# A change to a kernel

A Trainium2 kernel in raw Bass. Each change is traced through the code before it is run; then its result is given, and at the end why.

## The inputs

From the reference program:

~~~python
D_MODEL = 1024
BATCH = 1
SEQ = 256
DEPTH = 2
N_HEADS = 8
QK_NOPE_DIM = 64
QK_ROPE_DIM = 32
V_HEAD_DIM = 64
Q_LORA_RANK = 384
KV_LORA_RANK = 256
ROPE_THETA = 10000.0
Q_BLOCK = 128
CONV_CHANNELS = 512
CONV_WIDTH = 31
POOL_WINDOWS = (2, 4, 8, 16)
POOL_GROUPS = 4
POOL_CHANNELS = 512
POOL_GROUP_DIM = POOL_CHANNELS // POOL_GROUPS
N_BRANCHES = 3
D_FF = -(-8 * D_MODEL // (3 * 256)) * 256
EPS = 1e-6
IN_WIDTHS = (Q_LORA_RANK, KV_LORA_RANK, QK_ROPE_DIM, 2 * CONV_CHANNELS, POOL_CHANNELS, N_BRANCHES * D_MODEL)
D_IN = sum(IN_WIDTHS)
kernel_name = "hybrid_mla_conformer_pool_gated_block"
_drawn_inputs = setup_inputs
def setup_inputs(seed: int = 0) -> dict:
    key = jax.random.key(seed)
    ks = jax.random.split(key, 32)
    L, D = DEPTH, D_MODEL
    def dense(k, shape, fan_in):
        return jax.random.normal(k, shape, jnp.float32) * fan_in ** -0.5
    def gain(k, shape):
        return 1.0 + 0.02 * jax.random.normal(k, shape, jnp.float32)
    x = jax.random.normal(ks[0], (BATCH, SEQ, D), jnp.float32)
    offsets = jax.random.randint(ks[1], (BATCH, 1), 0, 4096, dtype=jnp.int32)
    positions = offsets + jnp.arange(SEQ, dtype=jnp.int32)[None, :]
    return {
        "x": x,
        "positions": positions,
        "mix_norm_pre": gain(ks[2], (L, D)),
        "w_in": dense(ks[3], (L, D, D_IN), D),
        "q_norm": gain(ks[4], (L, Q_LORA_RANK)),
        "w_uq": dense(ks[5], (L, Q_LORA_RANK, N_HEADS * (QK_NOPE_DIM + QK_ROPE_DIM)), Q_LORA_RANK),
        "kv_norm": gain(ks[6], (L, KV_LORA_RANK)),
        "w_uk": dense(ks[7], (L, KV_LORA_RANK, N_HEADS * QK_NOPE_DIM), KV_LORA_RANK),
        "w_uv": dense(ks[8], (L, KV_LORA_RANK, N_HEADS * V_HEAD_DIM), KV_LORA_RANK),
        "w_attn_o": dense(ks[9], (L, N_HEADS * V_HEAD_DIM, D), N_HEADS * V_HEAD_DIM),
        "conv_w": dense(ks[10], (L, CONV_WIDTH, CONV_CHANNELS), CONV_WIDTH),
        "conv_b": 0.02 * jax.random.normal(ks[11], (L, CONV_CHANNELS), jnp.float32),
        "conv_ln_g": gain(ks[12], (L, CONV_CHANNELS)),
        "conv_ln_b": 0.02 * jax.random.normal(ks[13], (L, CONV_CHANNELS), jnp.float32),
        "w_conv_o": dense(ks[14], (L, CONV_CHANNELS, D), CONV_CHANNELS),
        "pool_w": dense(ks[15], (L, POOL_GROUPS, POOL_GROUP_DIM, POOL_GROUP_DIM), POOL_GROUP_DIM),
        "pool_scale": 1.0 + 0.1 * jax.random.normal(ks[16], (L, POOL_CHANNELS), jnp.float32),
        "w_pool_o": dense(ks[17], (L, POOL_CHANNELS, D), POOL_CHANNELS),
        "w_mix_o": dense(ks[18], (L, D, D), D),
        "mix_norm_post": gain(ks[19], (L, D)),
        "ffn_norm_pre": gain(ks[20], (L, D)),
        "w_gate": dense(ks[21], (L, D, D_FF), D),
        "w_up": dense(ks[22], (L, D, D_FF), D),
        "w_down": dense(ks[23], (L, D_FF, D), D_FF),
        "ffn_norm_post": gain(ks[24], (L, D)),
    }
def setup_inputs(seed=0):
    import zlib
    import numpy as np
    out = dict(_drawn_inputs(seed))
    spreads = {}
    factors = {'q_norm': 8.0,
     'kv_norm': 8.0,
     'conv_ln_g': 12.088,
     'conv_ln_b': 21.094,
     'ffn_norm_post': 3.576,
     'pool_scale': 3.719}
    for name, (base, spread) in spreads.items():
        noise = np.random.default_rng([zlib.crc32(name.encode()), seed]).standard_normal(out[name].shape)
        drawn = base * np.exp(spread * noise) if base else spread * noise
        out[name] = __import__('jax').numpy.asarray(drawn.astype(out[name].dtype))
    for name, factor in factors.items():
        out[name] = (out[name] * factor).astype(out[name].dtype)
    return out
~~~

## The kernel

This version passes the check below. Parts that the changes do not touch are left out, as marked.

~~~python
from contextlib import ExitStack
import concourse.bass as bass
import numpy as np
from concourse import mybir
F32 = mybir.dt.float32
F32R = mybir.dt.float32r
I32 = mybir.dt.int32
ALU = mybir.AluOpType
ACT = mybir.ActivationFunctionType
AX_X = mybir.AxisListType.X
P = 128
LAYERS, SEQ, D = 2, 256, 1024
TOK = SEQ // P
KD = D // P
HEADS, NOPE, ROPE, VDIM = 8, 64, 32, 64
QK = NOPE + ROPE
HR = ROPE // 2
Q_RANK, KV_RANK = 384, 256
CONV, TAPS = 512, 31
# ... lines 20 to 22 left out
FT = D_FF // P
# ... lines 24 to 29 left out
WU = 1024
RING = 4
(U_G, U_A, U_CQ, U_CKV, U_Q, U_POOL, U_K, U_V, U_MT, U_GATE, U_POOLO, U_ATTNO, U_CONVO, U_MIX, U_FFN,
 U_LAST, U_DOWN, UNITS) = (0, 4, 8, 12, 16, 19, 23, 24, 25, 26, 50, 54, 58, 62, 70, 110, 114, 136)
# ... lines 34 to 55 left out
    before = PAIR[pair][:PAIR[pair].index(use)]
# ... lines 57 to 59 left out
    return len([u for u in upto if pair == 0 or u not in WIDE])
TP = (["X0", "X1", "X2", "X3", "HC0", "HC1", "CQ0", "CQ1", "CKV0", "CKV1", "Q0", "Q1", "Q2", "Q3", "MT0", "MT1",
       "K0", "K1", "K2", "K3", "P0", "P1", "P2", "P3", "O0", "P4", "P5", "P6", "P7", "O1",
# ... lines 63 to 69 stand in the diff
TP_FULL = (tp_fulls(T_USES - 2), tp_fulls(T_USES - 1))
M_Q, M_D, M_S, M_STAT = 0, 1, 2, 6
M_USES = 7
R_X, R_CQ, R_CKV, R_MIX, R_F, R_DOWN, NSTAT = 0, 2, 4, 6, 8, 10, 12
STAT_WIDTH = [D, D, Q_RANK, Q_RANK, KV_RANK, KV_RANK, D, D, D, D, D, D]
# ... lines 75 to 82 stand in the diff
def after_gate(i):
    half = i // 2
    if i % 2 == 0:
        return (half - 1 if 0 <= half - 1 < STEPS else None, half - 2 if 0 <= half - 2 < STEPS else None, None)
    return None, None, half - 2 if 0 <= half - 2 < STEPS else None
# ... lines 88 to 97 left out
def build(nc, W, par_d, const_d, gain_d, x_d, pos_d, out_d):
    with ExitStack() as ctx:
        def sb(name, shape, dt=F32):
            return ctx.enter_context(nc.sbuf_tensor(name, shape, dt))
        def sem(name):
            return ctx.enter_context(nc.semaphore(name))
        raw = sb("raw", [P, RING, WU])
        w_hi = sb("w_hi", [P, RING, WU], F32R)
        w_lo = sb("w_lo", [P, RING, WU], F32R)
# ... lines 107 to 109 left out
        hT_hi = sb("hT_hi", [P, FT, SEQ], F32R)
        hT_lo = sb("hT_lo", [P, FT, SEQ], F32R)
# ... lines 112 to 115 left out
        hc = sb("hc", [P, TOK, CONV])
        sg = sb("sg", [P, TOK, 512])
        u_sb = sb("u_sb", [P, TOK, 512])
# ... lines 119 to 122 left out
        gates = sb("gates", [P, TOK, 3 * D])
# ... lines 124 to 126 left out
        ident_r = sb("ident_r", [P, P], F32R)
        mask_r = sb("mask_r", [P, SEQ], F32R)
# ... lines 129 to 138 left out
        half = sb("half", [P, 1])
# ... lines 140 to 143 left out
        q_sb, k_sb = qk[:, 0], qk[:, 1]
        qk_flat = qk[:, :, :, :].rearrange("p a t n -> p (a t n)")
        probs = qk_flat[:, 0:1024].rearrange("p (b i n) -> p b i n", b=2, i=2)
# ... lines 147 to 152 stand in the diff
        hid = u_sb
        ident = const[:, K_ID:K_ID + P]
        ones = const[:, K_ONE:K_ONE + P]
        mask = const[:, K_MASK:K_MASK + P]
        acc = ctx.enter_context(nc.psum_tensor("acc", [P, 4, 512], F32))
        tp = ctx.enter_context(nc.psum_tensor("tp", [P, 2, 512], F32))
        misc = ctx.enter_context(nc.psum_tensor("misc", [P, 2, 512], F32))
        raw_in = [sem(f"raw_in{s}") for s in range(RING)]
        hi_done = sem("hi_done")
        lo_done = sem("lo_done")
        pool_lo = sem("pool_lo")
        unit_used = sem("unit_used")
        full = [sem(f"full{b}") for b in range(2)]
        free = [sem(f"free{b}") for b in range(4)]
        tp_full = [sem(f"tp_full{b}") for b in range(2)]
        tp_free = [sem(f"tp_free{b}") for b in range(2)]
        tp_hi = sem("tp_hi")
# ... lines 170 to 176 stand in the diff
        setup = sem("setup")
        ang_ready = sem("ang_ready")
        tables = sem("tables")
        half_set = sem("half_set")
        rhalf_done = sem("rhalf_done")
        mask_in = sem("mask_in")
# ... lines 183 to 214 left out
        def tokens(t):
            return slice(t * P, (t + 1) * P)
        def split3(ap, a):
            return ap.rearrange("p (a b) -> p a b", a=a)
        def f(ap):
            return ap.bitcast(F32)
        def lo_ready(eng, g):
            eng.wait_ge(pool_lo if on_pool(g) else lo_done, lo_count(g))
        def acc_full(eng, l, b, use):
# ... lines 224 to 228 left out
            else:
                eng.wait_ge(unit_used, l * UNITS + LAST_UNIT[pair][use] + 1)
        def acc_freed(eng, l, b, use):
            eng.wait_ge(free[b], l * FREED + freed(b // 2, use) + 1)
        def tp_filled(eng, l, n):
            if TP[n] == "MT1":
                eng.wait_ge(unit_used, l * UNITS + U_MT + 1)
            else:
                eng.wait_ge(tp_full[n % 2], l * TP_FULL[n % 2] + tp_fulls(n))
        def tp_emptied(eng, l, n):
            eng.wait_ge(tp_free[n % 2], l * (T_USES // 2) + n // 2 + 1)
        def hi_stored(eng, l, n):
            eng.wait_ge(tp_hi, l * len(HI_OF) + HI_OF.index(TP[n]) + 1)
        def misc_emptied(eng, l, b, use):
            eng.wait_ge(misc_free[b], l * M_USES + use + 1)
# ... lines 244 to 248 left out
        def _(sp):
            sp.dma_start(x[:, 0, :], x_d[0:P, :]).then_inc(x_in[0], 16)
            sp.dma_start(const[:, 0:K_ONE], const_d[:, 0:K_ONE]).then_inc(const_in, 16)
            sp.dma_start(par[:, :, :], par_d).then_inc(const_in, 16)
            sp.dma_start(pos_i[:, :], pos_d).then_inc(const_in, 16)
# ... lines 254 to 260 stand in the diff
                if l or n:
                    sp.wait_ge(yg_done, l * 8 + n * 4)
                sp.dma_start(gain[:, :], gain_d[l * 2 + n:l * 2 + n + 1, :].to_broadcast((P, D))
                             ).then_inc(gain_in, 16)
            for l in range(LAYERS):
                for u in range(UNITS):
                    load(l, u, unit_width(u))
# ... lines 268 to 271 left out
            for t in range(TOK):
                for h in range(2):
                    sp.wait_ge(x_ready[t], 4 * (LAYERS - 1) + 3 + h)
                    k = slice(512 * h, 512 * (h + 1))
                    sp.dma_start(out_d[t * P:(t + 1) * P, k], x[:, t, k]).then_inc(stored, 16)
            sp.wait_ge(stored, 16 * 2 * TOK)
        @block.tensor
        def _(pe):
            def mm3(out, a_hi, a_lo, b_hi, b_lo, start, stop):
                pe.matmul(out, a_hi, b_hi, start=start, stop=False)
                pe.matmul(out, a_hi, b_lo, start=False, stop=False)
                return pe.matmul(out, a_lo, b_hi, start=False, stop=stop)
            XT, HT = (xT_hi, xT_lo), (hT_hi, hT_lo)
            def tok_mm(g, t, kts, width, banks, srcT, first, last):
                s_hi, s_lo = srcT
                s = g % RING
                for i, kt in enumerate(kts):
                    for j, b in enumerate(banks):
                        c = (i * len(banks) + j) * width
                        mm = mm3(b, s_hi[:, kt, tokens(t)], s_lo[:, kt, tokens(t)],
# ... lines 292 to 294 left out
            for l in range(LAYERS):
# ... lines 296 to 306 left out
                def tp_wait(n):
                    if l * (T_USES // 2) + n // 2:
                        pe.wait_ge(tp_free[n % 2], l * (T_USES // 2) + n // 2)
                def misc_wait(b, use):
                    if l * M_USES + use:
                        pe.wait_ge(misc_free[b], l * M_USES + use)
                def col_group(u0, n, per, width, pair, use, srcT, kt0=0, beside=None, after=None, mid=None):
                    for i in range(n):
                        if beside:
                            beside(i)
                        unit_ready(u0 + i)
                        for t in range(TOK):
                            b = 2 * pair + t
                            if i == 0:
                                bank_free(b, use)
                            if t == 1 and i == n - 1 and mid:
                                mid()
                            kts = [kt0 + i * per + k for k in range(per)]
                            mm = tok_mm(base + u0 + i, t, kts, width, [acc[:, b, 0:width]], srcT,
                                        kt0, kt0 + n * per - 1)
                            if t == 1:
                                mm.then_inc(unit_used, 1)
                            elif i == n - 1:
                                mm.then_inc(full[pair], 1)
                        if after:
                            after(i)
                def transposes(n, blocks):
                    b = n % 2
                    tp_wait(n)
                    for i, (src, rows) in enumerate(blocks):
                        mm = pe.transpose(tp[0:rows, b, i * P:(i + 1) * P], src, ident)
                    mm.then_inc(tp_full[b], 1)
                def x_transposes(l, name, t):
                    for h in range(2):
# ... lines 341 to 346 left out
                        if n // 2:
                            pe.wait_ge(tp_free[b], n // 2)
                        for k in range(4):
                            mm = pe.transpose(tp[:, b, k * P:(k + 1) * P],
                                              x[:, t, (4 * h + k) * P:(4 * h + k + 1) * P], ident)
                        mm.then_inc(tp_full[b], 1)
                def first_group(u0, name, use):
                    for t in range(TOK):
# ... lines 355 to 357 left out
                        for i in range(4):
# ... lines 359 to 362 left out
                            mm = tok_mm(base + u0 + i, t, [2 * i, 2 * i + 1], 512, [acc[:, t, :]], XT, 0, KD - 1)
                            if t == 1:
                                mm.then_inc(unit_used, 1)
                            elif i == 3:
                                mm.then_inc(full[0], 1)
                def wide_group(u0, n, use, srcT, waits, ahead=None):
                    def one(i, t):
# ... lines 370 to 372 left out
                        mm = tok_mm(base + u0 + i, t, [i], 512, [acc[:, 2 * t, :], acc[:, 2 * t + 1, :]],
                                    srcT, 0, n - 1)
                        if t == 1:
                            mm.then_inc(unit_used, 1)
                        elif i == n - 1:
                            mm.then_inc(full[0], 1)
# ... lines 379 to 387 left out
                if l == 0:
                    x_transposes(0, "X", 0)
# ... lines 390 to 396 stand in the diff
                col_group(U_CQ, 4, 2, Q_RANK, 0, "CQ", XT, beside=hc_transposes)
                def cq_transposes(i):
                    if i == 2:
                        for t in range(TOK):
                            acc_freed(pe, l, t, "CQ")
                            transposes(TPN["CQ0"] + t, [(cq[:, t, c * P:(c + 1) * P], P) for c in range(3)])
                col_group(U_CKV, 4, 2, CKV_W, 1, "CKV", XT, beside=cq_transposes)
                for i in range(3):
                    unit_ready(U_Q + i)
                    for t in range(TOK):
# ... lines 407 to 410 left out
                        mm = tok_mm(base + U_Q + i, t, [i], 384, [acc[:, t, 0:384], misc[:, t, 0:384]], HT, 0, 2)
                        if t == 1:
                            mm.then_inc(unit_used, 1)
                        elif i == 2:
                            mm.then_inc(full[0], 1)
# ... lines 416 to 431 left out
                if l == 0:
                    pe.wait_ge(late_in, 16)
                for h in range(2):
                    misc_wait(h, M_D)
                    for g in range(2 * h, 2 * h + 2):
# ... lines 437 to 440 left out
                        mm = pe.matmul(misc[:, h, c + P:c + SEQ], u_sb[:, 1, g * P:(g + 1) * P],
                                       band[:, SEQ:BANDW], start=False, stop=True)
                    mm.then_inc(misc_full[h], 1)
                q_transposes(1)
                col_group(U_V, 1, 2, 512, 1, "V", HT, kt0=H_CKV)
                unit_ready(U_MT)
                for h in range(2):
                    misc_emptied(pe, l, h, M_D)
                    n = TPN["MT0"] + h
# ... lines 450 to 458 stand in the diff
                    if hh == 0:
                        pe.wait_ge(k_roped, l + 1)
                        pe.wait_ge(k_nope, l * TOK + (t + 1))
                    transposes(TPN["K0"] + n, [(k_sb[:, t, h * QK:(h + 1) * QK], QK)
                                               for h in range(4 * hh, 4 * hh + 4)])
                def scores(n):
                    hp, t = n // 2, n % 2
                    keys = (t + 1) * P
                    if n == 0 or n == 4:
                        for k in range(2):
                            tp_emptied(pe, l, TPN["K0"] + n // 2 + k)
                    if l == 0 and n == 0:
                        pe.wait_ge(mask_in, 1)
                    misc_wait(n % 2, M_S + n // 2)
                    pe.matmul(split3(misc[:, n % 2, 0:2 * keys], 2), ident_r[:, :],
                              mask_r[:, SEQ - keys:SEQ].unsqueeze(1).to_broadcast((P, 2, keys)),
# ... lines 475 to 484 stand in the diff
                    pe.wait_ge(exp_done, l * STEPS + (n + 1))
                    transposes(TPN[f"P{n}"], [(probs[:, n % 2, i, k * P:(k + 1) * P], P)
                                              for i in range(2) for k in range(t + 1)])
                def weighted_values(n):
                    hp, t = n // 2, n % 2
                    tp_emptied(pe, l, TPN[f"P{n}"])
                    for i in range(2):
                        h = 2 * hp + i
                        for k in range(t + 1):
                            mm = pe.matmul(misc[:, n % 2, i * VDIM:(i + 1) * VDIM],
                                           pT[:, n % 2, i * (t + 1) + k, :],
                                           v_sb[:, k, h * VDIM:(h + 1) * VDIM], start=k == 0, stop=k == t)
                    mm.then_inc(pv_done, 1)
# ... lines 498 to 523 left out
                def norm_variance():
                    pe.wait_ge(csum_done, l * 4 + 4)
                    misc_wait(1, M_STAT)
                    for t in range(TOK):
                        mm = pe.matmul(misc[:, 1, t:t + 1], csum[:, 1, tokens(t)], ones[:, 0:1],
                                       start=True, stop=True)
                    mm.then_inc(misc_full[1], 1)
                def norm_spread():
                    pe.wait_ge(diag_done, l * TOK + TOK)
                    pe.matmul(misc[:, 1, 0:SEQ], ones, diag[:, :], start=True, stop=True
                              ).then_inc(spread, 1)
                def pool_beside(i):
# ... lines 536 to 547 stand in the diff
                def merged_transposes(h):
                    for t in range(TOK):
                        pe.wait_ge(merged, l * 4 + (2 * h + t + 1))
# ... lines 551 to 558 stand in the diff
                col_group(U_CONVO + 2, 2, 2, 512, 1, "CONVO", HT, kt0=H_CONV, mid=lambda: merged_transposes(0))
                def mix_waits(i):
                    if i == 2:
                        merged_transposes(1)
                    if i % 4 == 0:
                        tp_emptied(pe, l, TPN["M0"] + i // 2)
                        tp_emptied(pe, l, TPN["M0"] + i // 2 + 1)
# ... lines 566 to 585 left out
                wide_group(U_DOWN, FT, "DOWN", HT, down_waits,
                           (lambda: x_transposes(l + 1, "X", 0)) if l + 1 < LAYERS else None)
        @block.scalar
        def _(act):
            act.dma_start(x[:, 1, :], x_d[P:2 * P, :]).then_inc(x_in[1], 16)
            act.preload_act_table(ACT.Sigmoid)
            for l in range(LAYERS):
                base = l * UNITS
                def hi(u):
                    g = base + u
                    s, width = g % RING, unit_width(u)
# ... lines 597 to 602 stand in the diff
                    ins.then_inc(hi_done, 1)
                def his(first, last):
                    for u in range(first, last):
                        hi(u)
# ... lines 607 to 622 left out
                def hi_T(name, dst, by=1.0):
                    n = TPN[name]
                    tp_filled(act, l, n)
                    w = dst.shape[1] * dst.shape[2]
                    act.activation(dst, split3(tp[0:dst.shape[0], n % 2, 0:w], dst.shape[1]), ACT.Copy, scale=by
                                   ).then_inc(tp_hi, 1)
# ... lines 629 to 659 left out
                his(4, 6)
                bank(0, "G")
                act.activation(sg[:, 0, :], acc[:, 0, :], ACT.Sigmoid, scale=stat(R_X)).then_inc(free[0], 1)
# ... lines 663 to 670 stand in the diff
                    n = TPN["HC0"] + t
# ... lines 672 to 678 stand in the diff
                                   scale=rstd(l, R_X + t)).then_inc(free[t], 1)
                his(16, 17)
                for t in range(TOK):
                    acc_freed(act, l, t, "CQ")
                    square(R_CQ + t, cq[:, t, 0:Q_RANK])
                for t in range(TOK):
                    hi_T(f"CQ{t}", hT_hi[:, H_CQ:H_CQ + 3, tokens(t)])
                his(17, 20)
                for t in range(TOK):
                    bank(2 + t, "CKV")
                    act.activation(cq[:, t, Q_RANK:Q_RANK + CKV_W], acc[:, 2 + t, 0:CKV_W], ACT.Copy,
                                   scale=rstd(l, R_X + t)).then_inc(free[2 + t], 1)
# ... lines 691 to 694 left out
                for t in range(TOK):
                    hi_T(f"CKV{t}", hT_hi[:, H_CKV:H_CKV + 2, tokens(t)])
                if l == 0:
                    act.wait_ge(ang_ready, 1)
                    act.activation(sin2[:, :, 0:HR], ang[:, 4], ACT.Sin, scale=-1.0)
                    act.activation(sin2[:, :, HR:ROPE], ang[:, 4], ACT.Sin)
# ... lines 701 to 710 stand in the diff
                    for t in range(TOK):
                        bank(t, "Q")
                        src, done = ((acc, free), (misc, misc_free))[half_]
                        act.activation(q_sb[:, t, 384 * half_:384 * (half_ + 1)], src[:, t, 0:384], ACT.Copy,
                                       scale=stat(R_CQ + t)).then_inc(done[t], 1)
                his(23, 27)
                for t in range(TOK):
# ... lines 718 to 727 stand in the diff
                    act.activation(k_sb[:, t, :].rearrange("p (h d) -> p h d", h=HEADS)[:, :, 0:NOPE],
                                   acc[:, t, :].rearrange("p (h d) -> p h d", h=HEADS), ACT.Copy,
                                   scale=stat(R_CKV + t)).then_inc(k_nope, 1)
                    act.wait_ge(k_nope, l * TOK + (t + 1))
# ... lines 732 to 740 stand in the diff
                    act.activation(v_sb[:, t, :], acc[:, 2 + t, :], ACT.Copy,
                                   scale=rstd(l, R_CKV + t)).then_inc(free[2 + t], 1)
# ... lines 743 to 748 stand in the diff
                def conv_silu():
                    act.wait_ge(scaled_done, l + 1)
                    for c in range(CT):
                        act.activation(sq[:, c, :], xc[:, c, :], ACT.Silu, scale=par[:, l, C_LG + c:C_LG + c + 1],
                                       bias=par[:, l, C_LB + c:C_LB + c + 1]).then_inc(csilu, 1)
                    act.wait_ge(csilu, l * CT + CT)
                    act.activation(hT_hi[:, H_CONV:H_CONV + CT, :], sq[:, :, :], ACT.Copy).then_inc(conv_hi, 1)
                def store_p(m):
# ... lines 757 to 761 left out
                    act.activation(pT[:, m % 2, 0:blocks, :], split3(tp[:, n % 2, 0:blocks * P], blocks),
                                   ACT.Copy).then_inc(tp_free[n % 2], 1)
                def exponentials(n):
                    keys = (n % 2 + 1) * P
# ... lines 766 to 771 left out
                for i in range(GATES):
# ... lines 773 to 776 left out
                    if i % 4 == 3:
                        pair, branch, h = j % 2, j // 2, j % 2
                        for t in range(TOK):
                            bank(2 * pair + t, f"GATE{j}")
                            act.activation(gates[:, t, branch * D + 512 * h:branch * D + 512 * (h + 1)],
                                           acc[:, 2 * pair + t, :], ACT.Tanh,
                                           scale=rhalf[:, l * TOK + t:l * TOK + t + 1]
# ... lines 784 to 791 stand in the diff
                    s_n, p_n, _ = after_gate(i)
                    if p_n is not None:
# ... lines 794 to 805 stand in the diff
                for t in range(TOK):
                    hi_T(f"M{2 + t}", xT_hi[:, 4:8, tokens(t)], 0.5)
                his(68, 70)
                entry(U_FFN, "F", R_F, "MIX", l, R_MIX, l * 4 + 2)
                his(74, 78)
# ... lines 811 to 841 left out
        def _(dve):
            dve.memset(hcT[:, :, 0:TAPS - 1], 0.0).then_inc(pad_zero, 1)
            dve.wait_ge(const_in, 48)
            def post_norm(l, t, which):
# ... lines 846 to 854 left out
                for h in range(2):
                    k = slice(512 * h, 512 * (h + 1))
# ... lines 857 to 859 left out
            for l in range(LAYERS):
                base = l * UNITS
                def lo(u):
                    g = base + u
                    if on_pool(g):
# ... lines 865 to 870 stand in the diff
                            in1=f(w_hi[:, s, first:end]), op0=ALU.mult, op1=ALU.subtract)
                    if not unit_scales(u):
                        ins = dve.tensor_tensor(w_lo[:, s, 0:width], raw[:, s, 0:width], f(w_hi[:, s, 0:width]),
                                                ALU.subtract)
                    ins.then_inc(lo_done, 1)
                def los(first, last):
                    for u in range(first, last):
                        lo(u)
# ... lines 879 to 884 left out
                def lo_T(name, dst, src_hi):
                    n = TPN[name]
                    hi_stored(dve, l, n)
                    a = dst.shape[1]
                    dve.tensor_tensor(dst, split3(tp[0:dst.shape[0], n % 2, 0:a * dst.shape[2]], a), f(src_hi),
                                      ALU.subtract).then_inc(tp_free[n % 2], 1)
# ... lines 891 to 916 left out
                tapped = [0]
                def taps(count):
                    for c, k in TAP_ORDER[tapped[0]:tapped[0] + count]:
                        i = l * len(TAP_ORDER) + tapped[0]
                        src = hcT[:, c, k:k + SEQ]
                        w = par[:, l, C_CW + c * TAPS + k:C_CW + c * TAPS + k + 1]
                        if k == 0:
                            ins = dve.tensor_scalar(cacc[:, c, :], src, w, par[:, l, C_CB + c:C_CB + c + 1],
                                                    ALU.mult, ALU.add)
                        else:
                            dve.wait_ge(conv_dve, i - CT + 1)
                            ins = dve.scalar_tensor_tensor(out=cacc[:, c, :], in0=src, scalar=w, in1=cacc[:, c, :],
                                                           op0=ALU.mult, op1=ALU.add)
                        ins.then_inc(conv_dve, 1)
                        tapped[0] += 1
# ... lines 932 to 938 left out
                los(3, 11)
                for t in range(TOK):
                    bank(2 + t, "A")
                    acc_freed(dve, l, t, "G")
# ... lines 943 to 965 stand in the diff
                    acc_freed(dve, l, t, "Q")
                    misc_emptied(dve, l, t, M_Q)
                qr = q_sb[:, :, :].rearrange("p t (h d) -> p t h d", h=HEADS)[:, :, :, NOPE:QK]
                rope(qr, qr).then_inc(q_roped, 1)
                los(23, 24)
                taps(3)
                los(24, 25)
# ... lines 973 to 975 left out
                dve.wait_ge(q_roped, l + 1)
                rope(k_sb[:, :, :].rearrange("p t (h d) -> p t h d", h=HEADS)[:, :, :, NOPE:QK],
# ... lines 978 to 998 stand in the diff
                def conv_centre():
                    dve.wait_ge(misc_full[0], l * 2 + 2)
                    dve.tensor_tensor(xc, cacc[:, :, :], misc[:, 0:1, 0:SEQ].to_broadcast((P, CT, SEQ)),
                                      ALU.subtract).then_inc(misc_free[0], 1)
                    misc_emptied(dve, l, 0, M_STAT)
                    dve.sem_inc(centred, 1)
                def conv_var():
                    dve.wait_ge(misc_full[1], l * 2 + 2)
                    dve.tensor_scalar(cvar[:, :], misc[:, 1, 0:TOK], EPS, None, ALU.add).then_inc(var_in, 1)
# ... lines 1008 to 1011 left out
                def conv_scale():
                    dve.wait_ge(spread, l + 1)
                    dve.tensor_tensor(xc, xc, misc[:, 1:2, 0:SEQ].to_broadcast((P, CT, SEQ)),
                                      ALU.mult).then_inc(misc_free[1], 1)
                    misc_emptied(dve, l, 1, M_STAT)
                    dve.sem_inc(scaled_done, 1)
                def conv_parts():
                    dve.wait_ge(conv_hi, l + 1)
                    dve.tensor_tensor(hT_lo[:, H_CONV:H_CONV + CT, :], sq[:, :, :],
                                      f(hT_hi[:, H_CONV:H_CONV + CT, :]), ALU.subtract).then_inc(conv_lo, 1)
                def maxima(n):
                    keys = (n % 2 + 1) * P
# ... lines 1024 to 1026 left out
                def divide(m):
# ... lines 1028 to 1031 left out
                    dve.tensor_tensor(split3(o_sb[:, t, 2 * hp * VDIM:2 * (hp + 1) * VDIM], 2),
                                      split3(misc[:, m % 2, 0:2 * VDIM], 2),
                                      rinv[:, m % 2, :].unsqueeze(2).to_broadcast((P, 2, VDIM)),
# ... lines 1035 to 1044 stand in the diff
                        divide(v_n)
                    lo(U_GATE + 4 + i)
                    if i in O_AFTER:
# ... lines 1048 to 1056 stand in the diff
                    g = gates[:, t, branch * D + 512 * h:branch * D + 512 * (h + 1)]
                    return dve.scalar_tensor_tensor(out=g, in0=g, scalar=1.0, in1=acc[:, b, :],
                                                    op0=ALU.add, op1=ALU.mult)
# ... lines 1060 to 1062 left out
                def merge(h):
                    gate_both(1, h, "CONVO")
                    for t in range(TOK):
                        acc_freed(dve, l, 2 * h + t, "CONVO")
                        dve.wait_ge(summed, l * 4 + (2 * h + t + 1))
                        g = gates[:, t, D + 512 * h:D + 512 * (h + 1)]
# ... lines 1069 to 1091 stand in the diff
                    name = f"M{n}"
                    hi_stored(dve, l, TPN[name])
                    dve.scalar_tensor_tensor(out=xT_lo[:, k, tokens(t)], in0=split3(tp[:, TPN[name] % 2, :], 4),
                                             scalar=0.5, in1=f(xT_hi[:, k, tokens(t)]), op0=ALU.mult,
                                             op1=ALU.subtract).then_inc(tp_free[TPN[name] % 2], 1)
# ... lines 1097 to 1140 left out
        def _(pool):
            pool.memset(half[:, :], -0.5).then_inc(half_set, 1)
# ... lines 1143 to 1149 left out
            def angles():
# ... lines 1151 to 1166 left out
                pool.sem_inc(ang_ready, 1)
            for l in range(LAYERS):
# ... lines 1169 to 1178 left out
                def lo(u):
                    g = base + u
                    assert on_pool(g)
                    s = g % RING
                    pool.wait_ge(hi_done, g + 1)
                    pool.tensor_tensor(w_lo[:, s, :], raw[:, s, :], f(w_hi[:, s, :]), ALU.subtract
                                       ).then_inc(pool_lo, 1)
                if l == 0:
                    lo(1)
                    lo(3)
                    pool.dma_start(const[:, K_ONE:NCONST], const_d[:, K_ONE:NCONST]).then_inc(late_in, 16)
# ... lines 1190 to 1216 left out
                pool.wait_ge(conv_dve, (l + 1) * len(TAP_ORDER))
# ... lines 1218 to 1231 left out
                lo(U_FFN)
                lo(U_FFN + 1)
                norm(R_MIX + 1)
                lo(U_FFN + 3)
                norm(R_F)
                norm(R_F + 1)
            norm(R_DOWN, LAYERS - 1)
            norm(R_DOWN + 1, LAYERS - 1)
def unit_width(u):
    if U_CQ <= u < U_CKV:
        return 2 * Q_RANK
    if U_CKV <= u < U_Q:
        return 2 * CKV_W
    if U_Q <= u < U_POOL:
        return HEADS * QK
    return 512 if u == U_MT else WU
def weight_stream(a):
    out = np.zeros((LAYERS, UNITS, P, WU), np.float32)
    def put(u0, w, per):
        L, K, n = w.shape
# ... lines 1252 to 1319 left out
~~~

## The check

Each version is built for the chip and then run in the instruction-level simulator with its race detector on. The run must end, and the outputs must be finite and agree with the reference within bounds. A version can fail by a data race, a semaphore race, a deadlock, NaN or inf, wrong values, a read of memory that it has not written, or a refusal by the build. The simulator fills memory that was never written with NaN and refuses most reads of bytes that still belong to an earlier tile.

## Change 1, to the kernel above

~~~diff
--- before.py
+++ after.py
@@ -63,7 +63,7 @@
        "M0", "M1", "M2", "M3", "F0", "F1", "F2", "F3"] + [f"H{i}" for i in range(10)] + ["HL0", "HL1"])
 TPN = {name: n for n, name in enumerate(TP)}
 T_USES = len(TP)
-HI_OF = [n for n in TP if n[:2] != "HC" and n[0] != "P"]
+HI_OF = [n for n in TP if n[:2] != "HC" and n[0] not in "PQK"]
 MUL_OF = [n for n in TP if n[0] in "XF"]
 def tp_fulls(n):
     return len([i for i in range(n % 2, n + 1, 2) if TP[i] != "MT1"])
@@ -75,8 +75,7 @@
 C_PRE, C_PREF, C_QN, C_KVN, C_PS, C_CB, C_LG, C_LB, C_CW, NPAR = 0, 8, 16, 19, 21, 25, 29, 33, 37, 161
 K_ID, K_FREQ, K_ONE, K_MASK, K_BAND, NCONST = 0, 128, 144, 272, 400, 1936
 BANDW = SEQ + P
-H_CQ, H_CKV, H_D, H_POOL, H_Q = 0, 3, 5, 9, 13
-H_K, H_O, H_CONV = 0, 13, 17
+H_CQ, H_CKV, H_O, H_POOL, H_CONV = 0, 3, 5, 9, 13
 STEPS = HEADS // 2 * TOK
 TAP_ORDER = [(c, k) for k in range(TAPS) for c in range(CT)]
 GATES = 24
@@ -147,6 +146,10 @@
         pT = qk_flat[:, 1024:2048].rearrange("p (b i n) -> p b i n", b=2, i=4)
         o_sb = qk_flat[:, 2048:3072].rearrange("p (t n) -> p t n", t=TOK)
         junk = qk_flat[:, 0:D]
+        pooled = sg[:, :, :].rearrange("p t n -> p (t n)").rearrange("p (g n) -> p g n", g=4)
+        q_t = [gates[:, hh, 2 * D:3 * D].rearrange("p (h s) -> p h s", h=4) for hh in range(2)]
+        k_t = [buf[:, :, :].rearrange("p t n -> p (t n)").rearrange("p (h s) -> p h s", h=4)
+               for buf in (u_sb, hc)]
         rope_a, rope_b = hc[:, 0, :], hc[:, 1, :]
         xc = hc[:, :, :].rearrange("p t n -> p (t n)").rearrange("p (c n) -> p c n", c=CT)
         sq = sg[:, :, :].rearrange("p t n -> p (t n)").rearrange("p (c n) -> p c n", c=CT)
@@ -170,7 +173,6 @@
         mul_done = sem("mul_done")
         misc_full = [sem(f"misc_full{b}") for b in range(2)]
         misc_free = [sem(f"misc_free{b}") for b in range(2)]
-        d_hi = sem("d_hi")
         const_in = sem("const_in")
         late_in = sem("late_in")
         x_in = [sem(f"x_in{t}") for t in range(TOK)]
@@ -254,7 +256,10 @@
             def load(l, u, width):
                 g = l * UNITS + u
                 if g >= RING:
-                    lo_ready(sp, g - RING)
+                    if (g - RING) % UNITS == U_MT:
+                        sp.wait_ge(unit_used, g - RING + 1)
+                    else:
+                        lo_ready(sp, g - RING)
                 sp.dma_start(raw[:, g % RING, 0:width], W[g * P:(g + 1) * P, 0:width]
                              ).then_inc(raw_in[g % RING], 16)
             def load_gain(l, n):
@@ -390,7 +395,7 @@
                 first_group(U_G, "X", "G")
                 col_group(U_A, 4, 2, 512, 1, "A", XT)
                 def hc_transposes(i):
-                    if i == 2:
+                    if i == 1:
                         for t in range(TOK):
                             acc_freed(pe, l, 2 + t, "A")
                             transposes(TPN["HC0"] + t, [(hc[:, t, c * P:(c + 1) * P], P) for c in range(CT)])
@@ -450,9 +455,8 @@
                     tp_wait(n)
                     for g in range(2 * h, 2 * h + 2):
                         s = (base + U_MT) % RING
-                        mm = mm3(tp[:, n % 2, (g % 2) * SEQ:(g % 2 + 1) * SEQ],
-                                 w_hi[:, s, g * P:(g + 1) * P], w_lo[:, s, g * P:(g + 1) * P],
-                                 hT_hi[:, H_D + g, :], hT_lo[:, H_D + g, :], True, True)
+                        mm = pe.matmul(tp[:, n % 2, (g % 2) * SEQ:(g % 2 + 1) * SEQ], raw[:, s, g * P:(g + 1) * P],
+                                       pooled[:, g, :], start=True, stop=True)
                     mm.then_inc(tp_full[n % 2] if h == 0 else unit_used, 1)
                 def k_transposes(n):
                     hh, t = n // 2, n % 2
@@ -475,10 +479,8 @@
                               start=True, stop=False)
                     for i in range(2):
                         h = 2 * hp + i
-                        q = slice(t * P, (t + 1) * P)
-                        mm = mm3(misc[:, n % 2, i * keys:(i + 1) * keys],
-                            hT_hi[0:QK, H_Q + h, q], hT_lo[0:QK, H_Q + h, q],
-                            hT_hi[0:QK, H_K + h, 0:keys], hT_lo[0:QK, H_K + h, 0:keys], False, i == 1)
+                        mm = pe.matmul(misc[:, n % 2, i * keys:(i + 1) * keys], q_t[h // 4][0:QK, h % 4, tokens(t)],
+                                       k_t[h // 4][0:QK, h % 4, 0:keys], start=False, stop=i == 1)
                     mm.then_inc(s_done, 1)
                 def p_transposes(n):
                     t = n % 2
@@ -536,12 +538,9 @@
                     if i == 0:
                         for h in range(2):
                             tp_emptied(pe, l, TPN["MT0"] + h)
-                    if i == 1:
                         norm_mean()
-                def attn_beside(i):
+                def norm_beside(i):
                     if i == 0:
-                        for half in range(2):
-                            tp_emptied(pe, l, TPN[f"O{half}"])
                         norm_variance()
                     if i == 1:
                         norm_spread()
@@ -551,8 +550,10 @@
                         transposes(TPN["M0"] + 2 * h + t, [(gates[:, t, (4 * h + k) * P:(4 * h + k + 1) * P], P)
                                                            for k in range(4)])
                 col_group(U_POOLO, 2, 2, 512, 0, "POOLO", HT, kt0=H_POOL, beside=pool_beside)
-                col_group(U_POOLO + 2, 2, 2, 512, 1, "POOLO", HT, kt0=H_POOL)
-                col_group(U_ATTNO, 2, 2, 512, 0, "ATTNO", HT, kt0=H_O, beside=attn_beside)
+                col_group(U_POOLO + 2, 2, 2, 512, 1, "POOLO", HT, kt0=H_POOL, beside=norm_beside)
+                for half in range(2):
+                    tp_emptied(pe, l, TPN[f"O{half}"])
+                col_group(U_ATTNO, 2, 2, 512, 0, "ATTNO", HT, kt0=H_O)
                 col_group(U_ATTNO + 2, 2, 2, 512, 1, "ATTNO", HT, kt0=H_O)
                 pe.wait_ge(conv_lo, l + 1)
                 col_group(U_CONVO, 2, 2, 512, 0, "CONVO", HT, kt0=H_CONV)
@@ -597,6 +598,9 @@
                     act.wait_ge(raw_in[s], 16 * (g // RING + 1))
                     if g >= RING:
                         act.wait_ge(unit_used, g - RING + 1)
+                    if u == U_MT:
+                        act.sem_inc(hi_done, 1)
+                        return
                     for first, end, col in unit_scales(u) or [(0, width, None)]:
                         by = 1.0 if col is None else par[:, l, col:col + 1]
                         ins = act.activation(w_hi[:, s, first:end], raw[:, s, first:end], ACT.Copy, scale=by)
@@ -663,8 +667,8 @@
                 his(6, 8)
                 bank(1, "G")
                 act.activation(sg[:, 1, :], acc[:, 1, :], ACT.Sigmoid, scale=stat(R_X + 1)).then_inc(free[1], 1)
-                act.preload_act_table(ACT.Tanh)
-                his(8, 13)
+                act.preload_act_table(ACT.Tanh if l else ACT.Sin)
+                his(8, 12)
                 if l == 0:
                     act.wait_ge(pad_zero, 1)
                 for t in range(TOK):
@@ -672,7 +676,7 @@
                     tp_filled(act, l, n)
                     act.activation(hcT[:, :, TAPS - 1 + t * P:TAPS - 1 + (t + 1) * P],
                                    split3(tp[:, n % 2, :], CT), ACT.Copy).then_inc(tp_free[n % 2], 1)
-                his(13, 16)
+                his(12, 16)
                 for t in range(TOK):
                     bank(t, "CQ")
                     act.activation(cq[:, t, 0:Q_RANK], acc[:, t, 0:Q_RANK], ACT.Copy,
@@ -701,10 +705,6 @@
                     act.activation(cos2[:, :, 0:HR], ang[:, 5], ACT.Sin)
                     act.activation(cos2[:, :, HR:ROPE], ang[:, 5], ACT.Sin).then_inc(tables, 1)
                     act.preload_act_table(ACT.Tanh)
-                    act.activation(ident_r[:, :], ident, ACT.Copy)
-                    act.wait_ge(late_in, 16)
-                    act.activation(mask_r[:, 0:P], ident, ACT.Copy, scale=0.0)
-                    act.activation(mask_r[:, P:SEQ], mask, ACT.Copy).then_inc(mask_in, 1)
                 his(22, 23)
                 act.wait_ge(ssq_done, l * NSTAT + R_MIX)
                 for half_ in range(2):
@@ -718,10 +718,14 @@
                     bank(2 + t, "POOL")
                     act.activation(u_sb[:, t, :], acc[:, 2 + t, :], ACT.Copy,
                                    scale=rstd(l, R_X + t)).then_inc(free[2 + t], 1)
-                def hi_q(hh):
-                    for t in range(TOK):
-                        hi_T(f"Q{2 * hh + t}", hT_hi[0:QK, H_Q + 4 * hh:H_Q + 4 * hh + 4, tokens(t)])
-                hi_q(0)
+                def store_T(name, dst):
+                    n = TPN[name]
+                    tp_filled(act, l, n)
+                    act.activation(dst, split3(tp[0:QK, n % 2, :], 4), ACT.Copy).then_inc(tp_free[n % 2], 1)
+                def store_q(hh):
+                    for t in range(TOK):
+                        store_T(f"Q{2 * hh + t}", q_t[hh][0:QK, :, tokens(t)])
+                store_q(0)
                 his(27, 28)
                 for t in range(TOK):
                     bank(t, "K")
@@ -732,9 +736,9 @@
                     act.sem_inc(free[t], 1)
                 for h in range(2):
                     act.wait_ge(misc_full[h], l * 2 + 1)
-                    act.activation(hT_hi[:, H_D + 2 * h:H_D + 2 * h + 2, :], split3(misc[:, h, :], 2),
-                                   ACT.Copy).then_inc(d_hi, 1)
-                hi_q(1)
+                    act.activation(pooled[:, 2 * h:2 * h + 2, :], split3(misc[:, h, :], 2),
+                                   ACT.Copy).then_inc(misc_free[h], 1)
+                store_q(1)
                 his(28, 29)
                 for t in range(TOK):
                     bank(2 + t, "V")
@@ -743,6 +747,11 @@
                 his(29, 30)
                 for h in range(2):
                     hi_T(f"MT{h}", hT_hi[:, H_POOL + 2 * h:H_POOL + 2 * h + 2, :])
+                if l == 0:
+                    act.activation(ident_r[:, :], ident, ACT.Copy)
+                    act.wait_ge(late_in, 16)
+                    act.activation(mask_r[:, 0:P], ident, ACT.Copy, scale=0.0)
+                    act.activation(mask_r[:, P:SEQ], mask, ACT.Copy).then_inc(mask_in, 1)
                 def conv_square():
                     act.wait_ge(centred, l + 1)
                     act.activation(sq[:, :, :], xc, ACT.Square).then_inc(sq_done, 1)
@@ -784,8 +793,7 @@
                                            ).then_inc(free[2 * pair + t], 1)
                     if i < 2:
                         for n in range(2 * i, 2 * i + 2):
-                            k = slice(H_K + 4 * i, H_K + 4 * i + 4)
-                            hi_T(f"K{n}", hT_hi[0:QK, k, tokens(n % 2)])
+                            store_T(f"K{n}", k_t[i][0:QK, :, tokens(n % 2)])
                     if i in O_AFTER:
                         half_ = O_AFTER.index(i)
                         hi_T(f"O{half_}", hT_hi[:, H_O + 2 * half_:H_O + 2 * half_ + 2, :])
@@ -794,12 +802,12 @@
                         store_p(p_n)
                     if s_n is not None:
                         exponentials(s_n)
-                act.preload_act_table(ACT.Silu)
-                his(54, 55)
+                    if i == 18:
+                        act.preload_act_table(ACT.Silu)
                 conv_square()
-                his(55, 59)
+                his(54, 57)
                 conv_silu()
-                his(59, 65)
+                his(57, 65)
                 for t in range(TOK):
                     hi_T(f"M{t}", xT_hi[:, 0:4, tokens(t)], 0.5)
                 his(65, 68)
@@ -865,6 +873,9 @@
                         return
                     s, width = g % RING, unit_width(u)
                     dve.wait_ge(hi_done, g + 1)
+                    if u == U_MT:
+                        dve.sem_inc(lo_done, 1)
+                        return
                     for first, end, col in unit_scales(u) or []:
                         ins = dve.scalar_tensor_tensor(
                             out=w_lo[:, s, first:end], in0=raw[:, s, first:end], scalar=par[:, l, col:col + 1],
@@ -943,23 +954,28 @@
                     stat_ready(dve, l, R_X + t)
                     dve.scalar_tensor_tensor(out=hc[:, t, :], in0=acc[:, 2 + t, :], scalar=rstd(l, R_X + t),
                                              in1=sg[:, t, :], op0=ALU.mult, op1=ALU.mult).then_inc(free[2 + t], 1)
-                los(11, 14)
+                los(11, 12)
                 for t in range(TOK):
                     tp_emptied(dve, l, TPN["HC0"] + t)
+                taps(4)
+                los(12, 13)
                 taps(3)
-                los(14, 16)
-                taps(3)
+                for u in range(13, 16):
+                    lo(u)
+                    taps(2)
                 los(16, 17)
                 for t in range(TOK):
                     lo_T(f"CQ{t}", hT_lo[:, H_CQ:H_CQ + 3, tokens(t)], hT_hi[:, H_CQ:H_CQ + 3, tokens(t)])
                 los(17, 18)
+                taps(1)
                 for u in range(18, 22):
                     lo(u)
                     taps(2)
                 for t in range(TOK):
                     lo_T(f"CKV{t}", hT_lo[:, H_CKV:H_CKV + 2, tokens(t)], hT_hi[:, H_CKV:H_CKV + 2, tokens(t)])
+                taps(3)
                 los(22, 23)
-                taps(3)
+                taps(2)
                 if l == 0:
                     dve.wait_ge(tables, 1)
                 for t in range(TOK):
@@ -978,21 +994,9 @@
                      cq[:, :, k0:k0 + ROPE].unsqueeze(2)).then_inc(k_roped, 1)
                 los(25, 26)
                 taps(3)
-                los(26, 27)
-                def lo_q(hh):
-                    for t in range(TOK):
-                        k = slice(H_Q + 4 * hh, H_Q + 4 * hh + 4)
-                        lo_T(f"Q{2 * hh + t}", hT_lo[0:QK, k, tokens(t)], hT_hi[0:QK, k, tokens(t)])
-                lo_q(0)
-                los(27, 28)
-                taps(2)
-                for h in range(2):
-                    dve.wait_ge(d_hi, l * 2 + (h + 1))
-                    k = slice(H_D + 2 * h, H_D + 2 * h + 2)
-                    dve.tensor_tensor(hT_lo[:, k, :], split3(misc[:, h, :], 2), f(hT_hi[:, k, :]),
-                                      ALU.subtract).then_inc(misc_free[h], 1)
-                lo_q(1)
-                los(28, 30)
+                for u in range(26, 30):
+                    lo(u)
+                    taps(3)
                 for h in range(2):
                     k = slice(H_POOL + 2 * h, H_POOL + 2 * h + 2)
                     lo_T(f"MT{h}", hT_lo[:, k, :], hT_hi[:, k, :])
@@ -1035,10 +1039,6 @@
                                       ALU.mult).then_inc(misc_free[m % 2], 1)
                 for i in range(GATES):
                     s_n, _, v_n = after_gate(i)
-                    if i < 2:
-                        for n in range(2 * i, 2 * i + 2):
-                            k = slice(H_K + 4 * i, H_K + 4 * i + 4)
-                            lo_T(f"K{n}", hT_lo[0:QK, k, tokens(n % 2)], hT_hi[0:QK, k, tokens(n % 2)])
                     if s_n is not None:
                         maxima(s_n)
                     if v_n is not None:
@@ -1048,9 +1048,8 @@
                         half_ = O_AFTER.index(i)
                         k = slice(H_O + 2 * half_, H_O + 2 * half_ + 2)
                         lo_T(f"O{half_}", hT_lo[:, k, :], hT_hi[:, k, :])
-                    if i >= 2:
-                        taps(4)
-                taps(len(TAP_ORDER) - tapped[0])
+                    taps(4)
+                assert tapped[0] == len(TAP_ORDER), tapped
                 def gate(branch, h, t, use):
                     b = 2 * h + t
                     bank(b, use)
@@ -1069,23 +1068,21 @@
                         dve.tensor_tensor(gates[:, t, 512 * h:512 * (h + 1)], g,
                                           gates[:, t, 2 * D + 512 * h:2 * D + 512 * (h + 1)],
                                           ALU.add).then_inc(merged, 1)
-                los(54, 55)
                 conv_centre()
-                los(55, 56)
+                los(54, 56)
                 gate_both(2, 0, "POOLO")
-                los(56, 58)
                 conv_var()
+                los(56, 57)
+                conv_scale()
                 gate_both(2, 1, "POOLO")
-                los(58, 59)
-                conv_scale()
-                los(59, 60)
+                conv_parts()
+                los(57, 59)
                 gate_both(0, 0, "ATTNO")
-                los(60, 62)
-                conv_parts()
+                los(59, 61)
                 gate_both(0, 1, "ATTNO")
-                los(62, 64)
+                los(61, 63)
                 merge(0)
-                los(64, 65)
+                los(63, 65)
                 def lo_m(n):
                     h, t = n // 2, n % 2
                     k = slice(4 * h, 4 * h + 4)
~~~

### Trace

1. Hunks in order.
 - `HI_OF` drops names starting with Q and K.
 - The `H_*` slots of hT become 0, 3, 5, 9, 13.
 - New views: `pooled` on sg, `q_t` on gates (branch 2), `k_t` on u_sb and hc.
 - `d_hi` is removed.
 - SP `load` waits on `unit_used` behind unit U_MT.
 - HC transposes move from i == 2 to i == 1.
 - MT and the score matmuls become single fp32 matmuls.
 - `norm_mean`, `norm_variance` and `norm_spread` move earlier, and the O wait moves to just before ATTNO.
 - ACT `hi(U_MT)` becomes a bare `sem_inc(hi_done)`, and DVE `lo(U_MT)` a bare `sem_inc(lo_done)`.
 - ACT preloads move. `store_T` stores Q and K, `pooled` is stored by ACT, and the mask copies move later.
 - DVE drops the Q, D and K low parts. The taps and the late `los` are redistributed.

2. hT slots. CQ takes 0-2, CKV 3-4, O 5-8, POOL 9-12, CONV 13-16. No two overlap, and FT tiles (22 units of U_DOWN) hold them all. Closed.

3. `HI_OF`. "CQ0" starts with C, so it stays. Q and K use `store_T`, which increments `tp_free[n % 2]` once and never touches `tp_hi`, and the matching DVE `lo_T` calls are deleted. Each use of tp still gives one free. Closed.

4. Is `pooled` (sg) safe? DVE reads sg for A, with `.then_inc(free[2 + t], 1)`. PE waits `acc_freed(pe, l, 2 + t, "A")` before the HC transposes, and ACT waits `tp_filled` on those long before it writes pooled. PE reads pooled after `misc_emptied(pe, l, h, M_D)`, the increment now attached to the ACT write. `sq` reuses sg only after ACT has waited on the MT fills. Closed.

5. `q_t` in gates 2D:3D. Branch 2 is first written at j = 4, that is i = 19. `after_gate(16)` gives s_n = 7, so ACT has run `exponentials(7)` by then, after the last scores. Partitions 0:96 are written by `store_T` and the same 96 are read. PE's wait on K's `tp_free` follows the Q stores on ACT. Closed.

6. `k_t`. u_sb is last read by PE's band matmuls, which ACT has waited for through `misc_full[h]`. hc is rope scratch until `k_roped`, which PE awaits before the K transposes. `xc` overwrites hc in `conv_centre`, after `misc_full[0]` from `norm_mean`, which PE issues after all scores; matmuls complete in program order. Closed.

7. Operands. raw, pooled, q_t and k_t are fp32 in SBUF, as pT and v_sb already are for PE. The widest output is 2 * 256 = 512 columns, one bank. The mask matmul keeps `start=True` and the later ones `start=False`, so the accumulation group is intact.

8. Taps. CT = 4, so the order has 4 * 31 = 124 entries. The printed calls before the gates come to 4+3+6+1+8+3+2+3+3+12 = 45, and 24 * 4 = 96 follow. 141 exceeds 124, but the slice in `taps` stops at 124, so the assert holds.

9. Deadlock in the early part? For HC at i == 1, PE has used unit 8. ACT's `his(8, 12)` needs unit 7 used for unit 11, and unit 7 is an A unit. DVE frees A after unit 10, and ACT stores HC after that. SP's load of unit 29 waits for MT to be used. MT needs pooled and V, and ACT reaches `his(29, 30)` after both. No cycle.

10. Deadlock in the late part? ACT `conv_square` needs `centred`, from `norm_mean` at the first POOLO unit. `hi(56)` needs unit 52 used. PE reaches unit 52 after `norm_variance`, which needs only the squares. `norm_spread` precedes unit 53 and needs `conv_var`, which DVE issues before `los(56, 57)`. `conv_parts` waits on ACT's `conv_silu`, which follows `his(54, 57)`. For `los(61, 63)`, unit 62 needs unit 58 used, and its bank is freed by `gate_both(0, 0)`. No cycle in the printed lines.

11. The bare increments. For u == 25 ACT runs:
 `act.wait_ge(raw_in[s], ...)`, `act.wait_ge(unit_used, g - RING + 1)`, `act.sem_inc(hi_done, 1)`.
 The call is `his(23, 27)`, so unit 24's ACTIVATE with `ins.then_inc(hi_done, 1)` comes immediately before. Is that ACTIVATE complete when the increment fires? In layer 0 the `unit_used` wait asks for 22, so units 0 to 21; unit 24 cannot be in it. `raw_in` concerns the DMA of unit 25 only. Neither waits for ACTIVATE 24.

12. Does queue order supply it? The PSUM page of the Trainium skill says that semaphore operations run on the sequencer, which waits only until earlier engine instructions are dispatched, so such an increment may fire while they are in flight. The kernel's other visible uses agree: `misc_emptied(dve, l, 0, M_STAT)` stands before `dve.sem_inc(centred, 1)`, and `act.wait_ge(k_nope, ...)` stands before `act.sem_inc(free[t], 1)`. Each waits for its own engine's completion first; the new one does not.

13. Who can be misled? In layer 0 `hi_done` is 24 after unit 23. `lo(24)` executes `hi_done >= 25` on DVE if unit 24 is not on Pool; `on_pool` is left out, but Pool's `lo` waits on the same count. Two increments can take 24 to 25: that of ACTIVATE 24 and the bare one of unit 25. If the second comes first, `f(w_hi[:, s, first:end])` is read while ACT is still writing it. Even unit 23 can be in flight, as nothing waits for it either. So the wait at 25 does not identify its increment. Layer 1 repeats this at 136 + 24.

14. The DVE counterpart: `lo_done` of unit 24 is followed by a rope and `dve.wait_ge(hi_done, g + 1)` before its bare increment. The rope's internals are left out, so this one is undecided; it is not needed for the finding.

15. Weighing. Buffers, bank use, tap counts and wait cycles close. What remains is the count on `hi_done`, where an increment not ordered behind the ACTIVATE before it can satisfy the wait meant for that ACTIVATE. The ambiguity belongs to the semaphore first, and the read of w_hi is its consequence. The forecast is a semaphore race on `hi_done`. The doubt is whether the checker orders a sequencer increment behind earlier engine work on the same queue.

Verdict before the run: it fails with a semaphore race (chance of passing: 36 in 100).

### Result

The version failed with a semaphore race.

~~~text
SemaphoreRace: Activation (I-5316) increments semaphore 104:hi_done from 25 to 26 and is not ordered after DVE (I-6704)'s wait for it >= 23, which can be met by Activation (I-5292) (incremented it to 23) and also by this update: on hardware the wait may pass after either.
~~~

## Trying a fix

Steps 11 to 13 found it: `act.sem_inc(hi_done, 1)` for unit 25 is the update from 25 to 26. DVE's wait for 23 is `lo(22)`. The increment must follow all earlier ones. Step 14's `lo_done` twin needs the same order.

~~~diff
--- before.py
+++ after.py
@@ -600,4 +600,5 @@
                         act.wait_ge(unit_used, g - RING + 1)
                     if u == U_MT:
+                        act.wait_ge(hi_done, g)
                         act.sem_inc(hi_done, 1)
                         return
@@ -875,4 +876,5 @@
                     dve.wait_ge(hi_done, g + 1)
                     if u == U_MT:
+                        dve.wait_ge(lo_done, lo_count(g) - 1)
                         dve.sem_inc(lo_done, 1)
                         return
~~~

Units 0 to `g - 1` each add one to `hi_done`, so the wait for `g` puts the bare increment after every increment an earlier wait counted. Both new waits ask only for earlier work of the same engine, so no cycle arises. `lo_count` is left out; `lo_ready` suggests that it likely includes its own unit, hence the minus one. A second fault hidden behind this one remains the main doubt, chiefly in the reused buffers. Chance of passing: 80 in 100.

The patched version passed the check.

The run confirms that waiting on `hi_done` for `g` cures the reported race; the patched version was not run on a chip. The `lo_done` wait was not tested alone, and no message reported that semaphore, so it may be more order than needed; its `lo_count(g) - 1` rests on a left-out helper. The sentence above that the increment must follow all earlier ones is stricter than the rule: an increment ordered after the waits themselves is safe as well. U_MT stays unsplit. Given up: ACT and DVE issue past U_MT only once their earlier increments of these counts have landed.

## Why change 1 failed

The deciding rule is on the Trainium skill's PSUM page: an increment attached to an engine instruction fires on that instruction's completion, while one that the sequencer executes alone can fire once earlier instructions are only dispatched. The bare increment of U_MT was thus ordered neither after the wait of `lo(22)` for 23 nor after the increments which that wait counted. Before the change, U_MT's own ACTIVATE and subtract carried `ins.then_inc(hi_done, 1)` and `ins.then_inc(lo_done, 1)`, behind earlier work in their FIFO queues.

By that rule a chip could be harmed too: DVE's `lo` could read `w_hi` before ACT finished it. Not run on a chip.

The trace in hindsight. Steps 11 to 13 decided it, and by the true cause. Step 13 followed the wait at 25 and mentioned unit 23; by the same argument the ambiguity reaches back to unit 22. The doubt in step 15 is settled: the checker does not order a sequencer increment behind earlier ACT work. The `lo_done` twin in step 14 rested on left-out rope lines and stays undecided, since the patched version guards it in the same run. Steps 9 and 10 relied partly on left-out helpers; the patched version keeps those schedules and ended without deadlock in the simulator.

To carry over. When a count is raised by a bare `sem_inc`, for instance in place of a removed engine instruction, check for each wait meant for earlier increments of that semaphore that the bare increment is ordered after the wait, or after the increments which the wait counts. Where the increments which the wait counts are all the engine's own, a wait for them, placed before the `sem_inc`, gives the second order; with neither order, the bare increment can satisfy a wait that was not meant for it.
